# A change to a kernel

A Trainium2 kernel in Tile. Each change is traced through the code before it is run; then its result is given, and at the end why.

## The inputs

From the reference program:

~~~python
D_MODEL = 1024
BATCH = 1
SEQ = 512
DEPTH = 2
MIX_WIDTH = D_MODEL // 2
N_BRANCH = 3
NORM_EPS = 1e-6
SGU_GROUPS = 4
SGU_CHUNK = 128
SGU_WIDTH = MIX_WIDTH
SGU_GROUP_DIM = SGU_WIDTH // SGU_GROUPS
SWA_HEADS = 8
SWA_KV_HEADS = 2
SWA_HEAD_DIM = MIX_WIDTH // SWA_HEADS
SWA_GROUP = SWA_HEADS // SWA_KV_HEADS
WINDOW = 128
ROPE_THETA = 500000.0
ROPE_DIM = SWA_HEAD_DIM // 4
DN_HEADS = 4
DN_HEAD_DIM = MIX_WIDTH // DN_HEADS
DN_CONV = 4
DN_CHUNK = 64
D_FF = ((8 * D_MODEL // 3 + 255) // 256) * 256
IN_WIDTHS = (SGU_WIDTH, SGU_WIDTH,
             SWA_HEADS * SWA_HEAD_DIM, SWA_KV_HEADS * SWA_HEAD_DIM, SWA_KV_HEADS * SWA_HEAD_DIM,
             3 * MIX_WIDTH, MIX_WIDTH, DN_HEADS, DN_HEADS,
             N_BRANCH * D_MODEL)
IN_COLS = sum(IN_WIDTHS)
kernel_name = 'hybrid_gated_parallel_mixers'
_first_inputs = setup_inputs
~~~

The reference program's inputs, by name, type and shape:

~~~text
x: float32 [1, 512, 1024]
positions: int32 [1, 512]
attn_norm: float32 [2, 1024]
w_in: float32 [2, 1024, 6920]
sgu_ln_g: float32 [2, 512]
sgu_ln_b: float32 [2, 512]
sgu_w: float32 [2, 4, 128, 128]
sgu_b: float32 [2, 4, 128]
attn_sinks: float32 [2, 8]
dn_conv_w: float32 [2, 4, 1536]
dn_a_log: float32 [2, 4]
dn_dt_bias: float32 [2, 4]
dn_norm: float32 [2, 128]
w_branch: float32 [2, 3, 512, 1024]
w_out: float32 [2, 1024, 1024]
ffn_norm: float32 [2, 1024]
w_gate_up: float32 [2, 1024, 5632]
w_down: float32 [2, 2816, 1024]
final_norm: float32 [1024]
~~~

## The kernel

This version passes the check below. Parts that the changes do not touch are left out, as marked.

~~~python
import math
from contextlib import ExitStack
import numpy as np
import concourse.bass as bass
import concourse.tile as tile
from concourse import mybir
from concourse._compat import with_exitstack
F32 = mybir.dt.float32
F32R = mybir.dt.float32r
I32 = mybir.dt.int32
AF = mybir.ActivationFunctionType
ALU = mybir.AluOpType
PE = mybir.EngineType.PE
AX = mybir.AxisListType
P = 128
T = 512
NCH = T // P
D = 1024
KT = D // P
DEPTH = 2
FF = 2816
KF = FF // P
EPS = 1e-6
HEAD_PERM = [0, 4, 1, 5, 2, 6, 3, 7]
# ... lines 25 to 32 stand in the diff
    return math.ldexp(round(m * (1 << bits)), e - bits)
@with_exitstack
def hybrid_kernel(ctx, tc, x0, pos, wi, wkv, wb, wo, wg, wd, gn, convw, lng, lnb, sguw, sgub,
                  sinks, alog, dtb, dnn, out, depth=DEPTH, dbg=None):
    nc = tc.nc
    PSUM = bass.MemoryType.PSUM
    dbg = dbg or {}
    const = ctx.enter_context(tc.tile_pool(name="const", bufs=1))
    lay = ctx.enter_context(tc.tile_pool(name="lay", bufs=1))
    base = ctx.enter_context(tc.tile_pool(name="base", bufs=1))
    wst = ctx.enter_context(tc.tile_pool(name="wst", bufs=3))
    psum = ctx.enter_context(tc.tile_pool(name="psum", bufs=4, space=PSUM))
    dram = ctx.enter_context(tc.tile_pool(name="dram", bufs=1, space=bass.MemoryType.DRAM))
    uid = [0]
    def nm(s):
        uid[0] += 1
        return f"{s}_{uid[0]}"
    pools = {}
    def pg(tag, name, shape=(P, T), dt=F32):
        return pools["mix"].tile(list(shape), dt, tag=tag, name=nm(name), bufs=PAGES[tag])
    def rot(name):
        return base.tile([P, T], F32, tag="rot", name=nm(name), bufs=N_ROT)
# ... lines 55 to 61 stand in the diff
    nc.gpsimd.memset(ones, 1.0)
    def tri(name, pattern, base_, cm, cmp):
        t = cst([P, P], name)
        nc.gpsimd.affine_select(t, ones, pattern=pattern, compare_op=cmp, fill=0.0, base=base_,
                                channel_multiplier=cm)
        return t
    ident = tri("ident", [[1, P]], 0, -1, ALU.is_equal)
# ... lines 69 to 76 stand in the diff
        nc.gpsimd.affine_select(v, v, pattern=[[b, P // b], [0, b]],
                                compare_op=ALU.is_ge, fill=0.0, base=b - 1, channel_multiplier=-1)
        blk[b] = t
    lm = {}
    for b in LEVELS:
        t = cst([P, P], f"lm{b}")
        nc.gpsimd.tensor_tensor(t, blk[2 * b], blk[b], ALU.subtract)
# ... lines 84 to 95 stand in the diff
    nc.vector.memset(nhalf, -0.5)
    cosT = cst([P, NCH, 8], "cosT")
    sinT = cst([P, NCH, 8], "sinT")
    def rope_tables():
        with tc.tile_pool(name="rope", bufs=1) as rp:
# ... lines 101 to 132 left out
    def wload(src, n=1024):
# ... lines 134 to 152 left out
    def tm_group(srcs, width, xs):
        banks = [mm_bank() for _ in range(NCH)]
        for j, src in enumerate(srcs):
            wh, wl = wload(src, 2 * width)
            for c in range(NCH):
                tk = slice(c * P, (c + 1) * P)
                for kk in range(2):
                    xh, xl = xs[2 * j + kk]
                    sl = slice(kk * width, (kk + 1) * width)
                    o = banks[c][:, :width]
                    nc.tensor.matmul(o, lhsT=xh[:, tk], rhs=wh[:, sl], start=j == 0 and kk == 0, stop=False)
                    nc.tensor.matmul(o, lhsT=xh[:, tk], rhs=wl[:, sl], start=False, stop=False)
                    nc.tensor.matmul(o, lhsT=xl[:, tk], rhs=wh[:, sl], start=False, stop=j == 3 and kk == 1)
        return banks
# ... lines 167 to 171 left out
    class Norm:
        def __init__(self, gi, final=False):
            self.gi = gi
            self.final = final
            self.acc = rot("sqacc")
            self.xs = []
        def add(self, k, xt):
            g = gnt[:, self.gi, k:k + 1]
            if not self.final:
                xh, xl = split_hl(k)
                nc.scalar.activation(xh, xt, AF.Copy, scale=g)
                nc.vector.scalar_tensor_tensor(xl, xt, g, xh.bitcast(F32), ALU.mult, ALU.subtract)
                self.xs.append((xh, xl))
            if k == 0:
                nc.scalar.activation(self.acc, xt, AF.Square)
            else:
                sq = rot("sq")
                nc.scalar.activation(sq, xt, AF.Square)
                nc.gpsimd.tensor_tensor(self.acc, self.acc, sq, ALU.add)
        def finish(self):
            ps = bank("pa")
            for c in range(NCH):
                nc.tensor.matmul(ps[:, c:c + 1], lhsT=self.acc[:, c * P:(c + 1) * P], rhs=ones[:, 0:1],
                                 start=True, stop=True)
            ms = base.tile([P, NCH], F32, tag="ms", name=nm("ms"), bufs=2)
            nc.vector.tensor_scalar(ms, ps[:, :NCH], 1.0 / D, EPS, ALU.mult, ALU.add)
            self.rst = base.tile([P, NCH], F32, tag="rst", name=nm("rst"), bufs=2)
            nc.gpsimd.tensor_tensor(self.rst, ms, nhalf[:, :NCH], ALU.pow)
            dg = rot("dg")
            nc.vector.tensor_tensor(dg.rearrange("p (c t) -> p c t", c=NCH),
                                    ident.unsqueeze(1).broadcast_to([P, NCH, P]),
                                    self.rst.unsqueeze(2).broadcast_to([P, NCH, P]), ALU.mult)
            pr = bank("pa")
            nc.tensor.matmul(pr, lhsT=ones, rhs=dg, start=True, stop=True)
            self.rep = base.tile([P, T], F32, tag="rep", name=nm("rep"))
            nc.vector.tensor_copy(self.rep, pr)
    xscr = dram.tile([KT, P, T], F32, name="xscr")
    def dump(name, ap):
        if name in dbg:
# ... lines 211 to 217 stand in the diff
            t = pool.tile(shape, F32, tag=name, name=nm(name))
            nc.sync.dma_start(t, src)
            return t
        cw = lp([P, 12, 4], "cw", convw[l])
        snk = lp([P, 8], "snk", sinks[l])
# ... lines 223 to 243 stand in the diff
            nc.scalar.activation(vt[:, c, :], banks[c][:, 128:256], AF.Copy, scale=r)
            nc.vector.tensor_scalar(ba[:, c, :], banks[c][:, 256:264], r, None, ALU.mult)
        def small(name, n=16, bufs=1):
            return lay.tile([P, n], F32, tag=name, name=nm(name), bufs=bufs)
        def v44(t):
            return t.rearrange("p (c h) -> p c h", h=4)
        bet = small("bet")
        nc.vector.tensor_scalar(v44(bet), ba[:, :, 0:4], -1.0, 80.0, ALU.mult, ALU.min)
        nc.scalar.activation(bet, bet, AF.Exp)
# ... lines 253 to 275 left out
        gg = small("gg")
# ... lines 277 to 282 left out
        egc, ekd, ecd = ex[:, 0:16], ex[:, 16:32], ex[:, 32:48]
        negc = small("negc")
# ... lines 285 to 288 left out
        zg = [pg("zg", "zg", [P, T]) for c in range(NCH)]
        def dn_proj(gi):
            qk, vv = [], []
            for hl in range(2):
                h = 2 * gi + hl
                t2 = [pg("fm", "dk", [P, T]), pg("fm", "dq", [P, T])]
                tv = pg("fm", "dv", [P, T])
                for which, dst in ((1, t2[0]), (0, t2[1]), (2, tv)):
                    ti = which * 4 + h
                    ps = fm_tile(wi[l, CI_QKV + ti], xs)
                    pre = rot("pre")
                    nc.vector.tensor_tensor(pre, ps, rep, ALU.mult)
                    cv = rot("cv")
                    nc.vector.tensor_scalar(cv, pre, cw[:, ti, 3:4], None, ALU.mult)
                    for i in (2, 1, 0):
                        n = 3 - i
                        nc.vector.scalar_tensor_tensor(cv[:, n:], pre[:, :T - n], cw[:, ti, i:i + 1], cv[:, n:],
                                                       ALU.mult, ALU.add)
                    nc.scalar.activation(pre, cv, AF.Tanh, scale=0.5)
                    nc.vector.scalar_tensor_tensor(dst, pre, 1.0, cv, ALU.add, ALU.mult)
# ... lines 309 to 363 stand in the diff
                        nc.tensor.matmul(o[:, a, :], lhsT=qk[hl][0][:, tk], rhs=qk[hl][a][:, tk],
# ... lines 365 to 409 stand in the diff
                    py = bank("pd")
                    for hl in range(2):
                        nc.tensor.matmul(py[:, hl * P:(hl + 1) * P], lhsT=bm[:, hl, :], rhs=Tm[:, hl, :],
# ... lines 413 to 425 stand in the diff
                        for hl in range(2):
                            nc.tensor.matmul(pz[:, hl * P:(hl + 1) * P], lhsT=ys[:, hl, :], rhs=U[:, hl, :],
                                             start=True, stop=True)
                            nc.tensor.matmul(pz[0:64, 256 + hl * 64:256 + (hl + 1) * 64], lhsT=U[0:64, hl, 0:64],
                                             rhs=ys[0:64, hl, 0:64], start=True, stop=True)
# ... lines 431 to 490 stand in the diff
                                     start=True, stop=True)
                if c > 0:
                    nc.vector.tensor_tensor(o_, h2(pa), o_, ALU.add)
# ... lines 494 to 509 stand in the diff
            nc.vector.scalar_tensor_tensor(w, w, 1.0 / 0.044715, x, ALU.add, ALU.mult)
# ... lines 511 to 520 stand in the diff
                gv = pg("gv", "gv", [P, T])
                nc.scalar.activation(gv, banks[c], AF.Copy, scale=rst[:, c:c + 1])
                gelu2(gv)
                vns.append(gv)
            us = []
            for m in range(4):
                ps = fm_tile(wi[l, CI_U + m], xs)
                u = pg("ax", "u", [P, T])
# ... lines 529 to 538 stand in the diff
                nc.vector.bn_stats(st6, gv)
                mv = lay.tile([P, 2], F32, tag="mv", name=nm("mv"), bufs=2)
                nc.vector.bn_aggr(mv, st6)
                rs = lay.tile([P, 1], F32, tag="rs", name=nm("rs"), bufs=2)
                nc.vector.tensor_scalar(rs, mv[:, 1:2], 4 * EPS, None, ALU.add)
                nc.gpsimd.tensor_tensor(rs, rs, nhalf[:, 0:1], ALU.pow)
                nc.vector.tensor_scalar(gv, gv, mv[:, 0:1], rs, ALU.subtract, ALU.mult)
                nc.gpsimd.tensor_tensor(gv, gv, lg_, ALU.mult)
                nc.gpsimd.tensor_tensor(gv, gv, lb_, ALU.add)
# ... lines 548 to 554 left out
                tk = slice(c * P, (c + 1) * P)
# ... lines 556 to 558 left out
        def sgu_branch(mxs, aH, aL):
            for c in range(NCH):
                tk = slice(c * P, (c + 1) * P)
# ... lines 562 to 565 left out
        def q_proj():
            banks = tm_group([wi[l, CI_Q + j] for j in range(4)], 512, xs)
            qks = []
            for c in range(NCH):
                qk = pg("aq", "aq", [P, 8, 64])
                nc.scalar.activation(qk.rearrange("p h d -> p (h d)"), banks[c], AF.Copy,
                                     scale=rst8[:, c:c + 1])
                qks.append(qk)
            return qks
        def attention(qks):
# ... lines 576 to 588 left out
            for c in range(NCH):
# ... lines 590 to 606 left out
                for j in range(4):
# ... lines 608 to 624 left out
                    for a in range(2):
                        nc.scalar.activation(pr[:, a, :w], pr[:, a, :w], AF.Exp, bias=ng[:, a:a + 1],
                                             accum_out=rsum[:, a:a + 1])
# ... lines 628 to 638 left out
                with tc.manual_schedule(engines={PE}):
                    for j in range(4):
                        for a in range(2):
                            i = 2 * j + a
                            for bb in range(nb):
                                nc.tensor.matmul(po[:, i * 64:(i + 1) * 64], lhsT=PT[j][:, a * nb + bb, :],
                                                 rhs=vt[:, c0 + bb, a * 64:(a + 1) * 64],
                                                 start=bb == 0, stop=bb == nb - 1)
                ob = qk
                nc.vector.tensor_tensor(ob, po.rearrange("p (h d) -> p h d", h=8),
                                        den.unsqueeze(2).broadcast_to([P, 8, 64]), ALU.mult)
                obs.append(ob.rearrange("p h d -> p (h d)"))
# ... lines 651 to 657 stand in the diff
                nc.scalar.copy(bH[i][:, tk], pt[:, i * P:(i + 1) * P])
                nc.vector.tensor_tensor(bL[i][:, tk], pt[:, i * P:(i + 1) * P], bH[i][:, tk].bitcast(F32),
                                        ALU.subtract)
        merged = [None] * KT
        gts = {}
        def gate(bi, m, tag):
            pgt = fm_tile(wi[l, CI_G + bi * KT + m], xs)
            gt = pg(tag, "gt")
            with tc.high_priority():
# ... lines 667 to 669 left out
        def branch(bi, bH, bL, first):
            bx = list(zip(bH, bL))
            w = None
            for m in range(KT):
# ... lines 674 to 679 left out
                gt = gts[bi, m]
                with tc.high_priority():
# ... lines 682 to 684 left out
                    else:
                        nc.gpsimd.tensor_tensor(merged[m], merged[m], gt, ALU.add)
        def z_proj():
            banks = tm_group([wi[l, CI_Z + j] for j in range(4)], 512, xs)
            for c in range(NCH):
                z = zg[c]
                nc.scalar.activation(z, banks[c], AF.Tanh, scale=rsth[:, c:c + 1])
                nc.vector.scalar_tensor_tensor(z, z, 1.0, banks[c], ALU.add, ALU.mult)
                zv = z.rearrange("p (h e) -> p h e", h=4)
                nc.vector.scalar_tensor_tensor(zv, zv, rsth[:, c:c + 1], dn.unsqueeze(1).broadcast_to([P, 4, P]),
# ... lines 695 to 710 stand in the diff
                mxs = sgu(vns, us, ln)
            for m in range(KT):
# ... lines 713 to 730 stand in the diff
                        to_branch([zg[c][:, (2 * gi + i) * P:(2 * gi + i + 1) * P] for i in range(2)],
                                  H[2 * gi:2 * gi + 2], L[2 * gi:2 * gi + 2], c)
            branch(2, H, L, False)
            for key in "ABC":
                for i in range(4):
# ... lines 736 to 742 stand in the diff
            ms_.append((mh, ml_))
        nx = Norm(2 * l + 1)
        xold = x0 if l == 0 else xscr
        for m in range(KT):
            ps = fm_tile(wo[l, m], ms_)
            xt = rot("xt")
            nc.sync.dma_start(xt, xold[m])
# ... lines 750 to 764 stand in the diff
                nc.gpsimd.tensor_tensor(s, s, rep2, ALU.mult)
                nc.vector.tensor_tensor(s, pup, s, ALU.mult)
                ah = fp.tile([P, T], F32R, tag=f"aH{i}", name=nm("aH"))
                al_ = fp.tile([P, T], F32R, tag=f"aL{i}", name=nm("aL"))
                nc.scalar.copy(ah, s)
                nc.gpsimd.tensor_tensor(al_, s, ah.bitcast(F32), ALU.subtract)
                act.append((ah, al_))
            nn = Norm(2 * DEPTH if last else 2 * l + 2, final=last)
            xf = []
            for m in range(KT):
                pd = mm_bank()
                for j, (k0, k1) in enumerate(((0, 8), (8, 16), (16, 22))):
                    w = wload(wd[l, m, :, k0 * P:k1 * P], (k1 - k0) * P)
                    fm_acc(pd, w, 0, act[k0:k1], j == 0, j == 2)
                if last:
                    xt = fp.tile([P, T], F32, tag=f"xf{m}", name=nm("xf"))
                else:
                    xt = rot("xt")
                nc.sync.dma_start(xt, xscr[m])
                nc.vector.tensor_tensor(xt, pd, xt, ALU.add)
                if not last:
# ... lines 786 to 804 stand in the diff
def _tiles_fm(w):
    K, C = w.shape
    return w.reshape(K // P, P, C // P, P).transpose(2, 1, 0, 3).reshape(C // P, P, K)
def _tiles_tm(w):
    K, C = w.shape
    return w.reshape(K // (2 * P), 2, P, C).transpose(0, 2, 1, 3).reshape(K // (2 * P), P, 2 * C)
def _rep(a):
    return np.ascontiguousarray(np.broadcast_to(a[..., None, :], a.shape[:-1] + (P,) + a.shape[-1:]))
def _layout(x, positions, attn_norm, w_in, sgu_ln_g, sgu_ln_b, sgu_w, sgu_b, attn_sinks, dn_conv_w, dn_a_log,
            dn_dt_bias, dn_norm, w_branch, w_out, ffn_norm, w_gate_up, w_down, final_norm):
    L = w_in.shape[0]
    cuts = np.cumsum([0, 512, 512, 512, 128, 128, 1536, 512, 4, 4, 3072])
    perm = np.concatenate([np.arange(h * 64, (h + 1) * 64) for h in HEAD_PERM])
    wi, wkv, wb, wg, wd, wo = [], [], [], [], [], []
    for l in range(L):
        u, v, q, k, vb, qkv, z, be, a, gt = [w_in[l][:, cuts[i]:cuts[i + 1]] for i in range(10)]
        wi.append(np.concatenate([_tiles_fm(qkv), _tiles_fm(u), _tiles_tm(q[:, perm]), _tiles_tm(v), _tiles_tm(z),
                                  _tiles_fm(gt)]))
        wkv.append(_tiles_tm(np.concatenate([k, vb, be, a], axis=1)))
# ... lines 824 to 849 left out
def kernel(**inputs):
    import concourse.bacc as bacc
    from concourse.bass_utils import run_bass_kernel_spmd
    lay = _layout(**{k: np.asarray(v) for k, v in inputs.items()})
    nc = bacc.Bacc("TRN2", target_bir_lowering=False, num_devices=1)
    arrays, args = {}, []
    for name in _ORDER:
        a = np.ascontiguousarray(lay[name])
        arrays[f"in_{name}"] = a
        args.append(nc.dram_tensor(f"in_{name}", a.shape, mybir.dt.from_np(a.dtype), kind="ExternalInput").ap())
# ... lines 860 to 865 left out
~~~

## The check

Each version is built for the chip and then run in the instruction-level simulator with its race detector on. The run must end, and the outputs must be finite and agree with the reference within bounds. A version can fail by a data race, a semaphore race, a deadlock, NaN or inf, wrong values, a read of memory that it has not written, or a refusal by the build. The simulator fills memory that was never written with NaN and refuses most reads of bytes that still belong to an earlier tile. Tile gives a tile its slot at its first write; tiles of one tag take their slots in the order in which the code first writes them, while other ready work may be reordered; a deadlock over slots is found when the kernel is built.

## Change 1, to the kernel above

~~~diff
--- before.py
+++ after.py
@@ -25,8 +25,9 @@
 LEVELS = [16, 32]
 CI_QKV, CI_U, CI_Q, CI_V, CI_Z, CI_G = 0, 12, 16, 20, 24, 28
 N_CI = 52
-PAGES = {"kv": 2, "aq": 4, "fm": 12, "zg": 4, "gv": 4, "ax": 8, "lk": 8, "gt": 4}
-N_ROT = 6
+PAGES = {"kv": 2, "aq": 4, "fm": 12, "zg": 4, "gv": 4, "ax": 8, "la": 8, "kd": 4, "gt": 4}
+BANKS = {"pa": 1, "pd": 3}
+N_ROT = 5
 PRIO = 6000
 def f32_bits(v, bits):
     m, e = math.frexp(v)
@@ -55,7 +56,7 @@
     def mm_bank():
         return psum.tile([P, 512], F32, tag="mm", name=nm("mm"))
     def bank(tag):
-        return psum.tile([P, 512], F32, tag=tag, name=nm(tag), bufs=2)
+        return psum.tile([P, 512], F32, tag=tag, name=nm(tag), bufs=BANKS[tag])
     def cst(shape, name, dt=F32):
         return const.tile(shape, dt, name=name, tag=name)
     ones = cst([P, P], "ones")
@@ -69,8 +70,10 @@
     tri_le = tri("tri_le", [[1, P]], 0, -1, ALU.is_ge)
     tri_gt = tri("tri_gt", [[-1, P]], 0, 1, ALU.is_gt)
     blk = {}
+    tmp = tc.tile_pool(name="tmpc", bufs=1, reuse_waits="tile")
+    tmpc = tmp.__enter__()
     for b in (16, 32, 64):
-        t = cst([P, P], f"blk{b}")
+        t = cst([P, P], f"blk{b}") if b == 16 else tmpc.tile([P, P], F32, name=f"blk{b}")
         v = t.rearrange("p (n b) -> p n b", b=b)
         nc.gpsimd.affine_select(v, ones.rearrange("p (n b) -> p n b", b=b), pattern=[[-b, P // b], [0, b]],
                                 compare_op=ALU.is_ge, fill=0.0, base=0, channel_multiplier=1)
@@ -84,12 +87,13 @@
         nc.gpsimd.tensor_tensor(t, t, tri_le, ALU.mult)
         lm[b] = t
     amask = cst([P, 2, P], "amask")
-    zer = cst([P, P], "zer")
+    zer = tmpc.tile([P, P], F32, name="zer")
     nc.gpsimd.memset(zer, 0.0)
     nc.gpsimd.affine_select(amask[:, 0, :], zer, pattern=[[1, P]], compare_op=ALU.is_gt, fill=-1e30, base=0,
                             channel_multiplier=-1)
     nc.gpsimd.affine_select(amask[:, 1, :], zer, pattern=[[-1, P]], compare_op=ALU.is_ge, fill=-1e30, base=0,
                             channel_multiplier=1)
+    tmp.__exit__(None, None, None)
     half = cst([P, 16], "half")
     nc.vector.memset(half, 0.5)
     nhalf = cst([P, 16], "nhalf")
@@ -211,7 +215,6 @@
             nc.sync.dma_start(dbg[name], ap)
     def layer(l, norm):
         xs = norm.xs
-        rst, rep = norm.rst, norm.rep
         mix = tc.tile_pool(name=f"mix{l}", bufs=1, reuse_waits="tile")
         pools["mix"] = mix.__enter__()
         def lp(shape, name, src, pool=lay):
@@ -223,21 +226,20 @@
         al = lp([P, 4], "al", alog[l])
         db = lp([P, 4], "db", dtb[l])
         dn = lp([P, P], "dn", dnn[l])
-        wsT = lp([P, 4, P], "wsT", sguw[l])
-        bsr = lp([P, 4, P], "bsr", sgub[l])
-        nc.gpsimd.tensor_tensor(wsT, wsT, tri_le.unsqueeze(1).broadcast_to([P, 4, P]), ALU.mult)
         nsnk = lay.tile([P, 8], F32, tag="nsnk", name=nm("nsnk"))
         nc.vector.tensor_scalar(nsnk, snk, -1.0, None, ALU.mult)
+        def br_tiles(th, tl):
+            return ([pg(th, "brH", dt=F32R) for i in range(4)], [pg(tl, "brL", dt=F32R) for i in range(4)])
+        kraw = pg("kv", "kraw", [P, NCH, P])
+        ba = lay.tile([P, NCH, 8], F32, tag="ba", name=nm("ba"))
+        banks = tm_group([wkv[l, j] for j in range(4)], 264, xs)
+        vt = pg("kv", "vt", [P, NCH, P])
+        norm.finish()
+        rst, rep = norm.rst, norm.rep
         rst8 = lay.tile([P, NCH], F32, tag="rst8", name=nm("rst8"))
         nc.vector.tensor_scalar(rst8, rst, 0.125, None, ALU.mult)
         rsth = lay.tile([P, NCH], F32, tag="rsth", name=nm("rsth"))
         nc.vector.tensor_scalar(rsth, rst, 0.5, None, ALU.mult)
-        def br_tiles():
-            return ([pg("ax", "brH", dt=F32R) for i in range(4)], [pg("ax", "brL", dt=F32R) for i in range(4)])
-        kraw = pg("kv", "kraw", [P, NCH, P])
-        ba = lay.tile([P, NCH, 8], F32, tag="ba", name=nm("ba"))
-        banks = tm_group([wkv[l, j] for j in range(4)], 264, xs)
-        vt = pg("kv", "vt", [P, NCH, P])
         for c in range(NCH):
             r = rst[:, c:c + 1]
             nc.scalar.activation(kraw[:, c, :], banks[c][:, 0:128], AF.Copy, scale=r)
@@ -309,55 +311,61 @@
                 qk.append(t2)
                 vv.append(tv)
             return qk, vv
-        def dn_group(gi, qk, vv, wk):
-            hs = [2 * gi, 2 * gi + 1]
-            def wt(shape, name, bufs=1):
-                return wk.tile(shape, F32, tag=name, name=nm(name), bufs=bufs)
-            def h2(t):
-                return t[:, :256].rearrange("p (h i) -> p h i", h=2)
-            def bc(m):
-                return m.unsqueeze(1).broadcast_to([P, 2, P])
-            def colb(t, i):
-                return t[:, i:i + 2].unsqueeze(2).broadcast_to([P, 2, P])
-            blkscr = dram.tile([8, 16 * 1032], F32, name=nm("blkscr"), tag=f"blkscr{gi}")
-            las, kns, fqs = [], [], []
-            for c in range(NCH):
+        class Delta:
+            def __init__(self, gi, qk, vv, wk):
+                self.gi, self.qk, self.vv, self.wk = gi, qk, vv, wk
+                self.blkscr = dram.tile([8, 16 * 1032], F32, name=nm("blkscr"), tag=f"blkscr{gi}")
+                self.kd = [pg("kd", "kd") for _ in range(2)]
+                self.la, self.ss = [], []
+                self.S = [None]
+                self.U = {}
+            def wt(self, shape, name, bufs=1):
+                return self.wk.tile(shape, F32, tag=name, name=nm(name), bufs=bufs)
+            def col(self, c):
+                return 4 * c + 2 * self.gi
+            def prep(self, c):
+                wt, qk, vv = self.wt, self.qk, self.vv
                 tk = slice(c * P, (c + 1) * P)
-                col = [4 * c + h for h in hs]
+                col = self.col(c)
+                lg = wt([P, 2, P], "lg", 1)
+                pe_ = bank("pd")
+                for hl in range(2):
+                    nc.gpsimd.tensor_scalar(lg[:, hl, :], tri_gt, gg[:, col + hl:col + hl + 1], 1.0, ALU.mult, ALU.mult)
+                    nc.tensor.matmul(pe_[:, hl * P:(hl + 1) * P], lhsT=lg[:, hl, :], rhs=tri_le, start=True, stop=True)
+                dc = wt([P, 2, P], "dc", 2)
+                nc.scalar.activation(dc, h2(pe_), AF.Exp)
+                nc.gpsimd.tensor_tensor(dc, dc, bc(tri_le), ALU.mult)
+                pq = bank("pd")
+                for hl in range(2):
+                    nc.tensor.transpose(pq[:, hl * P:(hl + 1) * P], qk[hl][1][:, tk], ident)
+                ss = wt([P, 4], "ss", 8)
+                jk = wt([P, P], "ojk", 1)
+                for hl in range(2):
+                    nc.scalar.activation(jk, pq[:, hl * P:(hl + 1) * P], AF.Square, accum_out=ss[:, 2 + hl:3 + hl])
+                self.ss.append(ss)
+                yield
                 pt = bank("pd")
-                pq = bank("pd")
                 for hl in range(2):
                     nc.tensor.transpose(pt[:, hl * P:(hl + 1) * P], qk[hl][0][:, tk], ident)
                     nc.tensor.transpose(pt[:, 256 + hl * P:256 + (hl + 1) * P], vv[hl][:, tk], ident)
-                    nc.tensor.transpose(pq[:, hl * P:(hl + 1) * P], qk[hl][1][:, tk], ident)
-                ss = wt([P, 4], "ss", 4)
-                jk = wt([P, P], "ojk", 2)
                 for hl in range(2):
                     nc.scalar.activation(jk, pt[:, hl * P:(hl + 1) * P], AF.Square, accum_out=ss[:, hl:hl + 1])
-                    nc.scalar.activation(jk, pq[:, hl * P:(hl + 1) * P], AF.Square, accum_out=ss[:, 2 + hl:3 + hl])
                 nc.vector.tensor_scalar(ss, ss, 4 * EPS, None, ALU.add)
                 nk = wt([P, 2], "nk", 2)
                 nc.gpsimd.tensor_tensor(nk, ss[:, 0:2], half[:, :2], ALU.pow)
                 sj = wt([P, 2], "sj", 2)
                 nc.vector.reciprocal(sj, ss[:, 0:2])
-                nc.vector.tensor_tensor(sj, sj, bet[:, col[0]:col[0] + 2], ALU.mult)
+                nc.vector.tensor_tensor(sj, sj, bet[:, col:col + 2], ALU.mult)
                 kds = wt([P, 2], "kds", 2)
-                nc.vector.tensor_tensor(kds, sj, ekd[:, col[0]:col[0] + 2], ALU.mult)
-                fqs.append(ss)
-                kn = pg("lk", "kn", [P, 2, 2, P])
-                nc.vector.tensor_tensor(kn[:, 0], pt[:, 0:256].rearrange("p (h d) -> p h d", h=2), colb(kds, 0), ALU.mult)
-                nc.vector.tensor_tensor(kn[:, 1], pt[:, 256:512].rearrange("p (h d) -> p h d", h=2), colb(nk, 0), ALU.mult)
-                kns.append(kn)
-                lg = wt([P, 2, P], "lg", 1)
-                pe_ = bank("pd")
-                for hl in range(2):
-                    nc.gpsimd.tensor_scalar(lg[:, hl, :], tri_gt, gg[:, col[hl]:col[hl] + 1], 1.0, ALU.mult, ALU.mult)
-                    nc.tensor.matmul(pe_[:, hl * P:(hl + 1) * P], lhsT=lg[:, hl, :], rhs=tri_le, start=True, stop=True)
-                dc = wt([P, 2, P], "dc", 2)
-                nc.scalar.activation(dc, h2(pe_), AF.Exp)
-                nc.gpsimd.tensor_tensor(dc, dc, bc(tri_le), ALU.mult)
+                nc.vector.tensor_tensor(kds, sj, ekd[:, col:col + 2], ALU.mult)
+                for hl in range(2):
+                    nc.vector.tensor_scalar(self.kd[hl][:, tk], pt[:, hl * P:(hl + 1) * P], kds[:, hl:hl + 1], None,
+                                            ALU.mult)
+                    nc.scalar.activation(vv[hl][:, tk], pt[:, 256 + hl * P:256 + (hl + 1) * P], AF.Copy,
+                                         scale=nk[:, hl:hl + 1])
+                yield
                 pgm = bank("pd")
-                la = pg("lk", "la", [P, 2, 2, P])
+                la = pg("la", "la", [P, 2, 2, P])
                 for hl in range(2):
                     o = pgm[:, hl * 256:(hl + 1) * 256].rearrange("p (a i) -> p a i", a=2)
                     for a in range(2):
@@ -365,45 +373,45 @@
                                          start=True, stop=True)
                     nc.vector.scalar_tensor_tensor(la[:, hl], o, sj[:, hl:hl + 1], bc(dc[:, hl, :]),
                                                    ALU.mult, ALU.mult)
-                las.append(la)
-                nc.gpsimd.dma_start(blkscr[2 * c:2 * c + 2, :P * P].rearrange("h (j i) -> j h i", i=P), la[:, :, 0, :])
-            nx = wt([64, 16, 16], "nx")
-            nc.gpsimd.dma_start(nx, blkscr.rearrange("m (n r) -> m n r", r=2064)[:, :, 0:2048]
-                                .rearrange("m n (j x) -> (m n) j x", x=P)[:, :, 0:16])
-            nc.vector.tensor_scalar(nx, nx, -1.0, None, ALU.mult)
-            tb = wt([64, 16, 16], "tb")
-            nc.gpsimd.memset(tb, 0.0)
-            nc.gpsimd.memset(tb.rearrange("p a b -> p (a b)")[:, 0:256:17], 1.0)
-            prd = wt([64, 240], "prd")
-            for i in range(1, 16):
-                v = prd[:, :i * i].rearrange("p (c k) -> p c k", k=i)
-                nc.vector.tensor_tensor(v, tb[:, 0:i, 0:i].rearrange("p k c -> p c k"),
-                                        nx[:, 0:i, i].unsqueeze(1).broadcast_to([64, i, i]), ALU.mult)
-                nc.vector.tensor_reduce(tb[:, i, 0:i], v, axis=AX.X, op=ALU.add)
-            ub = wt([64, 16, 16], "ub")
-            nc.vector.tensor_copy(ub, tb.rearrange("p i c -> p c i"))
-            tcol = []
-            for t, n_ in ((tb, "t"), (ub, "u")):
-                sc_ = dram.tile([64, 256], F32, name=nm("sc" + n_), tag=f"sc{n_}{gi}")
-                nc.gpsimd.dma_start(sc_, t.rearrange("p a b -> p (a b)"))
-                cc = wt([P, 8, 16], n_ + "c")
-                nc.gpsimd.dma_start(cc, sc_.rearrange("(m n) (i c) -> (n i) m c", n=8, c=16))
-                tcol.append(cc)
-            yield
-            S = None
-            for c in range(NCH):
-                tk = slice(c * P, (c + 1) * P)
-                col = [4 * c + h for h in hs]
-                la, kn = las[c], kns[c]
-                def expand(cc, name):
-                    t = wt([P, 2, P], name, 2)
+                self.la.append(la)
+                nc.gpsimd.dma_start(self.blkscr[2 * c:2 * c + 2, :P * P].rearrange("h (j i) -> j h i", i=P),
+                                    la[:, :, 0, :])
+                yield
+            def blocks(self):
+                wt, gi = self.wt, self.gi
+                nx = wt([64, 16, 16], "nx")
+                nc.gpsimd.dma_start(nx, self.blkscr.rearrange("m (n r) -> m n r", r=2064)[:, :, 0:2048]
+                                    .rearrange("m n (j x) -> (m n) j x", x=P)[:, :, 0:16])
+                nc.vector.tensor_scalar(nx, nx, -1.0, None, ALU.mult)
+                tb = wt([64, 16, 16], "tb")
+                nc.gpsimd.memset(tb, 0.0)
+                nc.gpsimd.memset(tb.rearrange("p a b -> p (a b)")[:, 0:256:17], 1.0)
+                prd = wt([64, 240], "prd")
+                for i in range(1, 16):
+                    v = prd[:, :i * i].rearrange("p (c k) -> p c k", k=i)
+                    nc.vector.tensor_tensor(v, tb[:, 0:i, 0:i].rearrange("p k c -> p c k"),
+                                            nx[:, 0:i, i].unsqueeze(1).broadcast_to([64, i, i]), ALU.mult)
+                    nc.vector.tensor_reduce(tb[:, i, 0:i], v, axis=AX.X, op=ALU.add)
+                ub = nx
+                nc.vector.tensor_copy(ub, tb.rearrange("p i c -> p c i"))
+                self.cols = []
+                for t, n_ in ((tb, "t"), (ub, "u")):
+                    sc_ = dram.tile([64, 256], F32, name=nm("sc" + n_), tag=f"sc{n_}{gi}")
+                    nc.gpsimd.dma_start(sc_, t.rearrange("p a b -> p (a b)"))
+                    cc = wt([P, 8, 16], n_ + "c", 2)
+                    nc.gpsimd.dma_start(cc, sc_.rearrange("(m n) (i c) -> (n i) m c", n=8, c=16))
+                    self.cols.append(cc)
+            def solve(self, c):
+                wt, la = self.wt, self.la[c]
+                def expand(cc, name, bufs):
+                    t = wt([P, 2, P], name, bufs)
                     for hl in range(2):
                         nc.gpsimd.tensor_tensor(t[:, hl].rearrange("p (n b) -> p n b", b=16),
                                                 cc[:, 2 * c + hl, :].unsqueeze(1).broadcast_to([P, 8, 16]),
                                                 blk[16].rearrange("p (n b) -> p n b", b=16), ALU.mult)
                     return t
-                Tm = expand(tcol[0], "Tm")
-                U = expand(tcol[1], "U")
+                Tm = expand(self.cols[0], "Tm", 2)
+                U = expand(self.cols[1], "Uc", 1)
                 for b in (16, 32):
                     bm = wt([P, 2, P], "bm", 2)
                     nc.gpsimd.tensor_tensor(bm, la[:, :, 0, :], bc(lm[b]), ALU.mult)
@@ -413,13 +421,14 @@
                                          start=True, stop=True)
                     ys = wt([P, 2, P], "ys", 2)
                     nc.scalar.copy(ys, h2(py))
+                    yield
                     pz = bank("pd")
                     if b == 16:
                         for hl in range(2):
                             nc.tensor.matmul(pz[:, hl * P:(hl + 1) * P], lhsT=U[:, hl, :], rhs=ys[:, hl, :],
                                              start=True, stop=True)
                         nc.vector.tensor_tensor(Tm, Tm, h2(pz), ALU.subtract)
-                        U = wt([P, 2, P], "U", 2)
+                        U = wt([P, 2, P], "U", 4)
                         for hl in range(2):
                             nc.vector.transpose(U[:, hl, :], Tm[:, hl, :])
                     else:
@@ -431,60 +440,67 @@
                         nc.vector.tensor_tensor(Tm[0:64, :, 0:64], Tm[0:64, :, 0:64],
                                                 pz[0:64, 256:384].rearrange("p (h i) -> p h i", h=2), ALU.subtract)
                         nc.vector.tensor_tensor(U, U, h2(pz), ALU.subtract)
+                    yield
                 py = bank("pd")
                 for hl in range(2):
                     nc.tensor.matmul(py[64:128, hl * 64:(hl + 1) * 64], lhsT=la[0:64, hl, 0, 64:128],
                                      rhs=Tm[0:64, hl, 0:64], start=True, stop=True)
                 ys = wt([P, 2, P], "ys", 2)
                 nc.scalar.copy(ys[64:128, :, 0:64], py[64:128, 0:128].rearrange("p (h i) -> p h i", h=2))
+                yield
                 pz = bank("pd")
                 for hl in range(2):
                     nc.tensor.matmul(pz[0:64, hl * 64:(hl + 1) * 64], lhsT=ys[64:128, hl, 0:64],
                                      rhs=U[64:128, hl, 64:128], start=True, stop=True)
                 nc.vector.tensor_scalar(U[0:64, :, 64:128], pz[0:64, 0:128].rearrange("p (h i) -> p h i", h=2),
                                         -1.0, None, ALU.mult)
-                if c == 0 and gi == 0:
+                self.U[c] = U
+                if c == 0 and self.gi == 0:
                     dump("U", U)
                     dump("la", la)
+                yield
+            def scan(self, c):
+                wt, qk, la, U, S = self.wt, self.qk, self.la[c], self.U[c], self.S[c]
+                tk = slice(c * P, (c + 1) * P)
+                col = self.col(c)
+                nv = [self.vv[hl][:, tk] for hl in range(2)]
                 if c > 0:
                     pk = bank("pd")
-                    x_ = wt([P, 2, P], "x")
                     for hl in range(2):
                         nc.tensor.matmul(pk[:, hl * P:(hl + 1) * P], lhsT=qk[hl][0][:, tk], rhs=S[:, hl, :],
                                          start=True, stop=True)
                     for hl in range(2):
-                        nc.vector.scalar_tensor_tensor(x_[:, hl, :], pk[:, hl * P:(hl + 1) * P],
-                                                       negc[:, col[hl]:col[hl] + 1], kn[:, 1, hl, :],
-                                                       ALU.mult, ALU.add)
-                else:
-                    x_ = kn[:, 1]
+                        nc.vector.scalar_tensor_tensor(nv[hl], pk[:, hl * P:(hl + 1) * P],
+                                                       negc[:, col + hl:col + hl + 1], nv[hl], ALU.mult, ALU.add)
+                    yield
                 pY = bank("pd")
                 for hl in range(2):
-                    nc.tensor.matmul(pY[:, hl * P:(hl + 1) * P], lhsT=U[:, hl, :], rhs=x_[:, hl, :],
-                                     start=True, stop=True)
-                y = wt([P, 2, P], "y", 1)
+                    nc.tensor.matmul(pY[:, hl * P:(hl + 1) * P], lhsT=U[:, hl, :], rhs=nv[hl], start=True, stop=True)
+                y = la[:, :, 0, :]
                 nc.scalar.copy(y, h2(pY))
-                Sp = S
+                yield
                 if c < NCH - 1:
                     pS = bank("pd")
                     for hl in range(2):
-                        nc.tensor.matmul(pS[:, hl * P:(hl + 1) * P], lhsT=kn[:, 0, hl, :], rhs=y[:, hl, :],
+                        nc.tensor.matmul(pS[:, hl * P:(hl + 1) * P], lhsT=self.kd[hl][:, tk], rhs=y[:, hl, :],
                                          start=True, stop=True)
-                    Sn = wt([P, 2, P], "S", 2)
+                    Sn = wt([P, 2, P], "S", 3)
                     if c == 0:
                         nc.vector.tensor_copy(Sn, h2(pS))
                     else:
                         for hl in range(2):
-                            nc.vector.scalar_tensor_tensor(Sn[:, hl, :], S[:, hl, :], ecd[:, col[hl]:col[hl] + 1],
+                            nc.vector.scalar_tensor_tensor(Sn[:, hl, :], S[:, hl, :], ecd[:, col + hl:col + hl + 1],
                                                            pS[:, hl * P:(hl + 1) * P], ALU.mult, ALU.add)
-                    S = Sn
-                o_ = wt([P, 2, P], "o", 2)
+                    self.S.append(Sn)
+                    yield
+                o_ = U
                 if c > 0:
                     pq = bank("pd")
                     for hl in range(2):
-                        nc.tensor.matmul(pq[:, hl * P:(hl + 1) * P], lhsT=qk[hl][1][:, tk], rhs=Sp[:, hl, :],
+                        nc.tensor.matmul(pq[:, hl * P:(hl + 1) * P], lhsT=qk[hl][1][:, tk], rhs=S[:, hl, :],
                                          start=True, stop=True)
-                    nc.vector.tensor_tensor(o_, h2(pq), colb(egc, col[0]), ALU.mult)
+                    nc.vector.tensor_tensor(o_, h2(pq), colb(egc, col), ALU.mult)
+                    yield
                 pa = bank("pd")
                 for hl in range(2):
                     nc.tensor.matmul(pa[:, hl * P:(hl + 1) * P], lhsT=la[:, hl, 1, :], rhs=y[:, hl, :],
@@ -494,16 +510,33 @@
                 else:
                     nc.scalar.copy(o_, h2(pa))
                 ms = wt([P, 2], "oms", 2)
-                jk = wt([P, P], "ojk", 2)
+                jk = wt([P, P], "ojk", 1)
                 for hl in range(2):
                     nc.scalar.activation(jk, o_[:, hl, :], AF.Square, accum_out=ms[:, hl:hl + 1])
                 f = wt([P, 2], "of", 2)
                 nc.vector.tensor_scalar(ms, ms, 1.0 / P, None, ALU.mult)
-                nc.vector.scalar_tensor_tensor(f, fqs[c][:, 2:4], 4 * P * EPS, ms, ALU.mult, ALU.add)
+                nc.vector.scalar_tensor_tensor(f, self.ss[c][:, 2:4], 4 * P * EPS, ms, ALU.mult, ALU.add)
                 nc.gpsimd.tensor_tensor(f, f, nhalf[:, :2], ALU.pow)
                 for hl in range(2):
-                    zh = zg[c][:, hs[hl] * P:(hs[hl] + 1) * P]
+                    h = 2 * self.gi + hl
+                    zh = zg[c][:, h * P:(h + 1) * P]
                     nc.vector.scalar_tensor_tensor(zh, o_[:, hl, :], f[:, hl:hl + 1], zh, ALU.mult, ALU.mult)
+                yield
+        def h2(t):
+            return t[:, :256].rearrange("p (h i) -> p h i", h=2)
+        def bc(m):
+            return m.unsqueeze(1).broadcast_to([P, 2, P])
+        def colb(t, i):
+            return t[:, i:i + 2].unsqueeze(2).broadcast_to([P, 2, P])
+        def interleave(*gens):
+            gens = [g for g in gens if g is not None]
+            while gens:
+                for g in list(gens):
+                    if next(g, StopIteration) is StopIteration:
+                        gens.remove(g)
+        def chain(*gens):
+            for g in gens:
+                yield from g
         def gelu2(x):
             w = rot("gw")
             nc.scalar.activation(w, x, AF.Square)
@@ -511,10 +544,13 @@
             nc.scalar.activation(w, w, AF.Tanh, scale=0.044715 * math.sqrt(2.0 / math.pi))
             nc.vector.scalar_tensor_tensor(x, w, 1.0, x, ALU.add, ALU.mult)
         def uv_proj():
-            lg_ = pg("ax", "lng", [P, T])
-            lb_ = pg("ax", "lnb", [P, T])
-            nc.sync.dma_start(lg_, lng[l])
-            nc.sync.dma_start(lb_, lnb[l])
+            par = []
+            for name, src, shape in (("lng", lng, [P, T]), ("lnb", lnb, [P, T]), ("wsT", sguw, [P, 4, P]),
+                                     ("bsr", sgub, [P, 4, P])):
+                t = pg("ax", name, shape)
+                nc.sync.dma_start(t, src[l])
+                par.append(t)
+            nc.gpsimd.tensor_tensor(par[2], par[2], tri_le.unsqueeze(1).broadcast_to([P, 4, P]), ALU.mult)
             banks = tm_group([wi[l, CI_V + j] for j in range(4)], 512, xs)
             vns = []
             for c in range(NCH):
@@ -529,10 +565,10 @@
                 nc.vector.tensor_tensor(u, ps, rep, ALU.mult)
                 gelu2(u)
                 us.append(u)
-            return vns, us, (lg_, lb_)
+            return vns, us, par
         def sgu(vns, us, ln):
             mxs = []
-            lg_, lb_ = ln
+            lg_, lb_, wsT, bsr = ln
             for c in range(NCH):
                 gv = vns[c]
                 st6 = lay.tile([P, 6], F32, tag="st6", name=nm("st6"), bufs=2)
@@ -651,7 +687,7 @@
             return obs
         def to_branch(srcs, bH, bL, c):
             tk = slice(c * P, (c + 1) * P)
-            pt = bank("pa")
+            pt = bank("pd")
             for i, s in enumerate(srcs):
                 nc.tensor.transpose(pt[:, i * P:(i + 1) * P], s, ident)
             for i in range(len(srcs)):
@@ -695,16 +731,23 @@
                                                ALU.mult, ALU.mult)
         box = {}
         with tc.tile_pool(name=f"dw{l}", bufs=1, reuse_waits="tile") as dw:
-            f0 = dn_proj(0)
-            f1 = dn_proj(1)
+            def hp():
+                return tc.high_priority(offset=PRIO)
+            d = []
+            for gi in range(2):
+                f = dn_proj(gi)
+                with hp():
+                    d.append(Delta(gi, *f, dw))
+                    for c in range(0, NCH, 2):
+                        interleave(d[gi].prep(c), d[gi].prep(c + 1))
+                    d[gi].blocks()
             z_proj()
-            with tc.high_priority(offset=PRIO):
-                for _ in dn_group(0, *f0, dw):
-                    pass
-                for _ in dn_group(1, *f1, dw):
-                    pass
+            with hp():
+                interleave(d[0].solve(0), d[1].solve(0))
+                for c in range(NCH):
+                    interleave(*[g for e in d for g in (e.scan(c), e.solve(c + 1) if c + 1 < NCH else None)])
             qks = q_proj()
-            with tc.high_priority(offset=PRIO):
+            with hp():
                 obs = attention(qks)
             vns, us, ln = uv_proj()
             with tc.high_priority(offset=PRIO):
@@ -713,18 +756,18 @@
                 gate(0, m, "fm")
             for m in range(PAGES["gt"]):
                 gate(1, m, "gt")
-            H, L = box["A"] = br_tiles()
+            H, L = box["A"] = br_tiles("ax", "ax")
             with tc.high_priority(offset=PRIO):
                 sgu_branch(mxs, H, L)
             branch(0, H, L, True)
-            H, L = box["B"] = br_tiles()
+            H, L = box["B"] = br_tiles("la", "la")
             with tc.high_priority(offset=PRIO):
                 for c in range(NCH):
                     to_branch([obs[c][:, i * P:(i + 1) * P] for i in range(4)], H, L, c)
             branch(1, H, L, False)
             for m in range(PAGES["gt"]):
                 gate(2, m, "gt")
-            H, L = box["C"] = br_tiles()
+            H, L = box["C"] = br_tiles("fm", "kd")
             with tc.high_priority(offset=PRIO):
                 for gi in range(2):
                     for c in range(NCH):
@@ -736,7 +779,7 @@
                     dump(f"out{key.lower()}{i}", box[key][0][i].bitcast(F32))
         ms_ = []
         for k in range(KT):
-            mh = pg("lk", "mH", dt=F32R)
+            mh = pg("ax", "mH", dt=F32R)
             ml_ = pg("aq" if k < 4 else "gv", "mL", dt=F32R)
             nc.scalar.activation(mh, merged[k], AF.Copy, scale=0.5)
             nc.vector.scalar_tensor_tensor(ml_, merged[k], 0.5, mh.bitcast(F32), ALU.mult, ALU.subtract)
@@ -750,15 +793,17 @@
             nc.vector.tensor_tensor(xt, ps, xt, ALU.add)
             nc.sync.dma_start(xscr[m], xt)
             nx.add(m, xt)
-        nx.finish()
         mix.__exit__(None, None, None)
         last = l == depth - 1
         with tc.tile_pool(name=f"ffn{l}", bufs=1, reuse_waits="tile") as fp:
-            hx, rep2 = nx.xs, nx.rep
+            hx = nx.xs
             act = []
             for i in range(KF):
                 pgt = fm_tile(wg[l, 2 * i], hx)
                 pup = fm_tile(wg[l, 2 * i + 1], hx)
+                if i == 0:
+                    nx.finish()
+                    rep2 = nx.rep
                 s = rot("s")
                 nc.vector.tensor_tensor(s, pgt, rep2, ALU.mult)
                 nc.scalar.activation(s, s, AF.Silu)
@@ -786,19 +831,20 @@
                     nc.sync.dma_start(xscr[m], xt)
                 nn.add(m, xt)
                 xf.append(xt)
-            nn.finish()
             if last:
+                nn.finish()
                 for m in range(KT):
                     nc.vector.scalar_tensor_tensor(xf[m], xf[m], gnt[:, nn.gi, m:m + 1], nn.rep,
                                                    ALU.mult, ALU.mult)
                     nc.sync.dma_start(out[m], xf[m])
         return nn
     norm = Norm(0)
-    for k in range(KT):
-        xt = rot("xt")
-        nc.sync.dma_start(xt, x0[k])
-        norm.add(k, xt)
-    norm.finish()
+    with tc.tile_pool(name="x0", bufs=1, reuse_waits="tile") as xp:
+        for k in range(KT):
+            xt = xp.tile([P, T], F32, name=f"x0_{k}")
+            with tc.high_priority():
+                nc.sync.dma_start(xt, x0[k])
+            norm.add(k, xt)
     rope_tables()
     for l in range(depth):
         norm = layer(l, norm)
~~~

### Trace

1. Hunks in order.
 - `PAGES`: `lk` 8 becomes `la` 8 plus `kd` 4. `BANKS` sets pa 1, pd 3. `N_ROT` goes 6→5.
 - `blk32`, `blk64` and `zer` move to a temporary pool `tmpc`.
 - `norm.finish()` moves after the first `tm_group`; `rst`, `rep` are read after it.
 - `wsT`, `bsr` move from `lay` to `ax` pages.
 - `dn_group` becomes `Delta` with generators `prep`, `solve`, `scan` and a plain method `blocks`; `prep` is interleaved over two chunks of one head pair, `solve` and `scan` for both head pairs. New bufs: `Uc` 1, `U` 4, `S` 3, `ojk` 1, `ss` 8.
 - Results are written in place over `vv`, `la`, `U`, `nx`.
 - Branch pages become ax/ax, la/la, fm/kd. `mH` goes to `ax`. `to_branch` uses pd.
 - `nx.finish()` moves into the first FFN trip. x0 loads use a new pool.

2. PSUM total: mm 4 + pa 1 + pd 3 = 8 banks, the whole memory as the Trainium skill gives it. Does `finish` need two pa banks? `ps` is read by the `ms` op, and `pr` is first written after `dg`, which depends on `ms`. One bank suffices. The pa uses in attention and `sgu` are in left-out lines.

3. `tmpc`: `lm[16]` reads blk32−blk16 and `lm[32]` reads blk64−blk32, both before `tmp.__exit__`. `blk[16]` stays in const for `expand`. `zer` is last read by `amask`, also before the exit. Do blk32 and blk64 share a slot? Each has its own explicit `name=`, in the same style as `xscr`. If both took one tag, blk64 would wait on blk32, whose last read comes later. Distinct names make that unlikely.

4. Deferred finish. `Norm.add` does not need rst, and `tm_group` reads only `xs`. It fills 4 mm banks; `finish` uses pa, so it is not blocked by them. `r = rst[...]`, `rst8` and `rsth` come after `rst, rep = norm.rst, norm.rep`. In the FFN, `rep2` is set at i == 0 before its first read. `acc` keeps one rot slot, leaving 4; xt with sq, or pre with cv, needs two. `rep` has one buffer: the next write waits on the last FFN read, which is earlier code. No cycle.

5. Space: pages 46→50 is +8 KiB per partition. Rot gives −2, const −1.5, `wsT`/`bsr` −4. In dw, `U` is +2, `Uc` +1, `S` +1, `tc`/`uc` +1, while `x` −1, `y` −1, `o` −2, `ub` −1, `ojk` −0.5. The net is close to zero. The old total cannot be formed from the printed lines, but growth is small.

6. `fm`: each `dn_proj` takes 2·3 = 6, so both take 12. Gate 0 takes 8 after the scans release them, and C's H takes the other 4. `kd`: 2 per Delta, 4 in all, then C's L 4. `la`: 2·4 = 8, then B's 8. `ax`: 4 parameters + 4 u = 8, then A's 8, then mH's 8. Could A wait on a u? `sgu_branch` gets only `mxs`, and the old code already needed all 8 ax slots for A with u in six-slot use, so `mxs` cannot keep u there. The new local unpack `lg_, lb_, wsT, bsr = ln` supplies `sgu`. Four lines of `sgu_branch` are left out.

7. `prep(0)` and `prep(1)` interleaved with `ojk` 1. jk(0) is written in phase one and again after the yield, while jk(1) is first written between them. So Square(1) waits for phase two of chunk 0. Is that a cycle? pd order is pe0, pq0, pe1, pq1, pt0, pt1. pe0, pq0 and pe1 are released by `dc` (2 slots) and Square(0). pq1 stays occupied until jk(1). pt0 takes another of the three banks; its Squares are independent of chunk 1 and release jk(0). ScalarE work that is ready may be placed ahead of the held Square. Resolved. `dc`, `nk`, `sj`, `kds` have two slots for two chunks; `ss` has 8 for 2·4.

8. In-place `vv`: the transpose into `pt` reads `vv[hl][:, tk]`, then the activation writes the same columns with `scale=nk`. The dependency is tracked. Values equal the old `kn[:, 1]`, and `kd` equals `kn[:, 0]`. Append order for `la` and `ss` in interleave is chunk c, then c+1, so indices match.

9. `blocks`: `ub = nx` is written after all reductions have read nx; `tb` holds the result. `tc`, `uc` have 2 slots for two Deltas. The furthest scratch read is 7·2064 + 15·128 + 15 = 16383, inside the written 16384.

10. `solve` with `Uc` 1: d1's Uc write waits for d0's b=16 `pz`. pd order puts d1's py before d0's pz. Does d1's py need Uc? It uses `lhsT=bm, rhs=Tm`; bm comes from `la` and `lm`. So GpSimd can place bm ahead of the held Uc, py(d1) is written, pz(d0) follows, and Uc frees. `Tm`, `bm` and `ys` have two slots for two solvers.

11. `U` 4: at trip c, two U[c] are read by scan while two U[c+1] are made. Trip c+1 reuses slots released by scan(c). `self.U[c]` is set before the next interleave, since interleave drains its generators.

12. `S` 3. At c = 0, S1 of d0 and d1 take 2. At c = 1, d0's S2 takes the third, and d1's S2 waits for d0's S1, last read by d0's `pq`. Meanwhile d1's pS keeps one pd bank. Order: d0.pS, d0 solve, d1.pS, d1 solve, d0.pq. The solve banks drain independently, so d0.pq finds one of the other two and S1 frees. At c = 2, d0's S3 takes a slot freed by d1's pq of trip 1, or an equal one. At c = 3 none is made. No cycle.

13. `y = la[:, :, 0, :]`: the last reads are in solve(c), which finished in the previous trip, and the earlier DMA; both tracked. `la[:, hl, 1, :]` is untouched for `pa`. `o_ = U` overwrites U after pY has read it; pq reads `S = self.S[c]`, the old state as `Sp` was. At c = 0 only `copy(o_)` is used.

14. Operands: new PSUM readers are on VectorE and ScalarE; GpSimd's touch only SBUF. The `kd` tensor_scalar has one PSUM input.

15. Forecast: no failure found in the printed lines. The riskiest access is the single `Uc`/`ojk` slot and the third S slot under interleaving; `lhsT=bm[:, hl, :], rhs=Tm[:, hl, :]` closes the first, and the three pd banks close the others. Residual risk is a deadlock over slots or a space refusal. A pass is expected.

Verdict before the run: it passes the check (chance of passing: 77 in 100).

### Result

The version passed the check.

## Why change 1 passed

A near version deadlocked:

~~~text
DeadlockException: Deadlock detected!
Tile tb_275_1348 (needed by I-1349, InstMemset from kernel.py::386) is waiting for a slot of tag 'tb' of pool 'dw0' (bufs=1); all of that tag's slots are held by tb_175_877.
Tile dc_140_736 (needed by I-737, InstActivation from kernel.py::335) is waiting for a slot of tag 'dc' of pool 'dw0' (bufs=2); all of that tag's slots are held by dc_128_704, dc_134_720.
Tile lg_226_1169 (needed by I-1171, InstTensorScalarPtr from kernel.py::332) is waiting for a slot of tag 'lg' of pool 'dw0' (bufs=1); all of that tag's slots are held by lg_144_746.
[cut]
~~~

From that version to this one (the hunks that bear on the fault; 9 others are left out):

~~~diff
--- before.py
+++ after.py
@@ -738,5 +739,6 @@
                 with hp():
                     d.append(Delta(gi, *f, dw))
-                    interleave(*[d[gi].prep(c) for c in range(NCH)])
+                    for c in range(0, NCH, 2):
+                        interleave(d[gi].prep(c), d[gi].prep(c + 1))
                     d[gi].blocks()
             z_proj()
~~~

The tight place is `prep`. `dc` (2 slots) is written before the first `yield` and last read by the `la` op after the second. `jk` (tag `ojk`, 1 slot) is written on both sides of the first `yield`.

`for c in range(0, NCH, 2):` with `interleave(d[gi].prep(c), d[gi].prep(c + 1))` keeps two chunks open. The `pd` order is pe0, pq0, pe1, pq1, pt0, pt1, pgm0, pgm1. Only pq1 waits, for chunk 0's jk; pt0 finds a bank, its Squares free that jk, and both `dc` tiles fit.

The near version ran `interleave(*[d[gi].prep(c) for c in range(NCH)])`. All four chunks' pe and pq then precede pt0. dc_140 is the third `dc` of the group, held off by dc_128 and dc_134, whose `la` readers come only after pgm0 and pgm1. So pe2 stays occupied. Likely pq1 and pq2 fill the other two `pd` banks behind the single jk, and pt0 is never reached. lg_144, still held, fits a fourth pe matmul without a bank. lg_226 and tb_275, of the second group, queue behind.

The deciding rule, that tiles of one tag take their slots in code order at their first write, comes from the statement of the check; the message shows which slots were still held.

On a chip. No chip run of this version is shown, and a pass in the simulator leaves that open.

The trace in hindsight. The forecast was right. Step 7 decided it: it walked pe0, pq0, pe1, pq1, pt0, pt1 over three banks, saw that pq1 alone is held by jk, and counted two `dc` slots for two chunks. It did not say that the pairing in `range(0, NCH, 2)` is what limits the open chunks. The pass settles the doubts over `Uc`, the third `S` slot and space, which step 5 could not total. Step 3's naming of `blk32`/`blk64` and step 6's view of what `mxs` holds rested on a guess or left-out lines.

To carry over. When generators are interleaved, count for each tag how many tiles are first written before the earliest one's last access, along with the PSUM banks held meanwhile, and compare both with `bufs`.
